# A change to a kernel

A Trainium2 kernel in raw Bass. Each change is traced through the code before it is run; then its result is given, and at the end why.

## The inputs

From the reference program:

~~~python
D_MODEL = 2048
BATCH = 1
SEQ = 256
DEPTH = 1
HEAD_DIM = 128
LRU_BLOCKS = 6
LRU_BD = 128
LRU_W = LRU_BLOCKS * LRU_BD
LRU_C = 8.0
CONV_W = 4
SWA_HEADS = 6
SWA_W = SWA_HEADS * HEAD_DIM
DILATED_PATTERNS = ((128, 1), (512, 4), (2048, 16))
SB_HEADS = 4
SB_W = SB_HEADS * HEAD_DIM
MIX_W = LRU_W + SWA_W + SB_W
IN_W = 2 * LRU_W + 3 * SWA_W + 3 * SB_W
Q_BLOCK = 128
REL_BUCKETS = 32
REL_MAX_DIST = 2048
PEER_HEADS = 8
PEER_NKEYS = 128
PEER_EXPERTS = PEER_NKEYS * PEER_NKEYS
PEER_DQ = 256
PEER_TOPK = 16
TOK_BLOCK = 128
NEG_INF = -1e30
EPS = 1e-6
kernel_name = "hybrid_lru_dilated_stickbreak_peer_block"
_drawn_inputs = setup_inputs
def setup_inputs(seed: int = 0) -> dict:
    key = jax.random.key(seed)
    ks = jax.random.split(key, 24)
    D = D_MODEL
    f32 = jnp.float32
    def nrm(k, shape, s):
        return jax.random.normal(k, shape, f32) * s
    u = jax.random.uniform(ks[13], (DEPTH, LRU_W), f32, minval=0.9, maxval=0.999)
    sig = u ** (1.0 / LRU_C)
    lam = jnp.log(sig) - jnp.log1p(-sig)
    return {
        "x": nrm(ks[0], (BATCH, SEQ, D), 1.0),
        "c": nrm(ks[1], (BATCH, D), 1.0),
        "w_mod": nrm(ks[2], (DEPTH, D, 6 * D), 0.5 * D ** -0.5),
        "b_mod": nrm(ks[3], (DEPTH, 6 * D), 0.02),
        "norm_mix": 1.0 + nrm(ks[4], (DEPTH, D), 0.02),
        "norm_ffn": 1.0 + nrm(ks[5], (DEPTH, D), 0.02),
        "w_in": nrm(ks[6], (DEPTH, D, IN_W), D ** -0.5),
        "conv_w": nrm(ks[7], (DEPTH, CONV_W, LRU_W), CONV_W ** -0.5),
        "conv_b": nrm(ks[8], (DEPTH, LRU_W), 0.02),
        "lru_w_rec": nrm(ks[9], (DEPTH, LRU_BLOCKS, LRU_BD, LRU_BD), LRU_BD ** -0.5),
        "lru_b_rec": nrm(ks[10], (DEPTH, LRU_W), 0.02),
        "lru_w_in": nrm(ks[11], (DEPTH, LRU_BLOCKS, LRU_BD, LRU_BD), LRU_BD ** -0.5),
        "lru_b_in": nrm(ks[12], (DEPTH, LRU_W), 0.02),
        "lru_lambda": lam,
        "rel_bias": nrm(ks[14], (REL_BUCKETS, SWA_HEADS), 0.1),
        "gnorm_lru": 1.0 + nrm(ks[15], (DEPTH, LRU_W), 0.02),
        "gnorm_swa": 1.0 + nrm(ks[16], (DEPTH, SWA_W), 0.02),
        "gnorm_sb": 1.0 + nrm(ks[17], (DEPTH, SB_W), 0.02),
        "w_out": nrm(ks[18], (DEPTH, MIX_W, D), MIX_W ** -0.5),
        "peer_wq": nrm(ks[19], (DEPTH, D, PEER_HEADS * PEER_DQ), D ** -0.5),
        "peer_subkeys": nrm(ks[20], (DEPTH, PEER_HEADS, 2, PEER_NKEYS, PEER_DQ // 2), (PEER_DQ // 2) ** -0.5),
        "peer_u": nrm(ks[21], (DEPTH, PEER_EXPERTS, D), D ** -0.5),
        "peer_v": nrm(ks[22], (DEPTH, PEER_EXPERTS, D), 1.0),
        "final_norm": 1.0 + nrm(ks[23], (D,), 0.02),
    }
def setup_inputs(seed=0):
    import zlib
    import numpy as np
    out = dict(_drawn_inputs(seed))
    spreads = {}
    factors = {'norm_mix': 3.73,
     'conv_b': 2.819,
     'lru_b_rec': 31.574,
     'lru_b_in': 24.613,
     'rel_bias': 3.337,
     'gnorm_lru': 96.27,
     'gnorm_swa': 99.625,
     'gnorm_sb': 124.255,
     'final_norm': 23.201,
     'norm_ffn': 18.718}
    for name, (base, spread) in spreads.items():
        noise = np.random.default_rng([zlib.crc32(name.encode()), seed]).standard_normal(out[name].shape)
        drawn = base * np.exp(spread * noise) if base else spread * noise
        out[name] = jnp.asarray(drawn.astype(out[name].dtype))
    for name, factor in factors.items():
        out[name] = (out[name] * factor).astype(out[name].dtype)
    return out
~~~

## The kernel

This version passes the check below. Parts that the changes do not touch are left out, as marked.

~~~python
from contextlib import ExitStack
import concourse.bass as bass
import numpy as np
from concourse import mybir
P = 128
F32 = mybir.dt.float32
F32R = mybir.dt.float32r
I32 = mybir.dt.int32
U32 = mybir.dt.uint32
ALU = mybir.AluOpType
ACT = mybir.ActivationFunctionType
AX = mybir.AxisListType
T = 256
TT = T // P
D = 2048
KD = D // P
# ... lines 17 to 27 left out
NB = 128
XA, QC, KC, VC, QB, KB, VB, GA, NZ = 0, 6, 10, 14, 18, 24, 30, 36, 42
N_OUT = NZ
N_WQ = N_OUT + KD
N_U = N_WQ + KD
W_RING = 4
N_SLAB = KD
# ... lines 35 to 37 left out
M_G2 = M_C2 + KD
M_ALL = M_G2 + KD
M_RING0 = 6
M_RING = 4
M_MID = 36
OUT_ORDER = (*range(12, 16), *range(0, 12))
LAST = 3
G2_RING = 2
# ... lines 46 to 51 stand in the diff
V_RING = 8
# ... lines 53 to 60 stand in the diff
_at = 0
for _name, _n in (("c", KD), ("norm_mix", KD), ("norm_ffn", KD), ("b_mod", 6 * KD),
                  ("conv_w", CONV_W * LRU_N), ("conv_b", LRU_N), ("b_rec", LRU_N), ("b_in", LRU_N),
# ... lines 64 to 68 left out
N_CST = 2 * P
MIX = {"after": (0, P), "strict": (P, T), "bar": (P + T, T), "times": (P + 2 * T, T)}
N_MIX = P + 3 * T
N_SHIFT = T + P
class Steps:
    def __init__(self, engine, sem):
        self.engine, self.sem, self.n = engine, sem, 0
    def did(self, ins):
        ins.then_inc(self.sem, 1)
        self.n += 1
# ... lines 79 to 85 stand in the diff
            return ctx.enter_context(nc.semaphore(name))
        base = (nc.sbuf_base + 31) // 32 * 32
        size = (nc.sbuf_usable_end - base) // 4 - 8
        ctx.enter_context(nc.sbuf_tensor("slab", [P, size], F32))
        def at(name, kb, shape, dt=F32):
            assert kb * 256 + int(np.prod(shape)) <= size, name
            return nc.alloc_sbuf_tensor_at(name, [P, *shape], dt, offset=base + int(kb * 1024))
# ... lines 93 to 96 left out
        modv = at("modv", 3.5, [6, KD])
# ... lines 98 to 101 left out
        wraw = at("wraw", 13.5, [W_RING, KD, P])
# ... lines 103 to 154 left out
        top_v = at("top_v", k, [TT, HC, TOPK]); k += 2
        top_i = at("top_i", k, [TT, HC, TOPK], U32); k += 2
        top_f = at("top_f", k, [TT, HC, TOPK]); k += 2
        best_i = at("best_i", k, [PEER_H, TOPK], I32); k += 0.5
        half_i = at("half_i", k, [PEER_H, TOPK], I32); k += 0.5
# ... lines 160 to 186 stand in the diff
        def banks(b, *shape):
            n = int(np.prod(shape))
            flat = ps[:, b:b + (n + 511) // 512, :].rearrange("p a b -> p (a b)")[:, 0:n]
            names = "abcd"[:len(shape)]
            if len(shape) == 1:
                return flat
            return flat.rearrange(f"p ({' '.join(names)}) -> p {' '.join(names)}",
                                  **{names[i]: shape[i] for i in range(1, len(shape))})
# ... lines 195 to 200 left out
        ps_bo = banks(2, SB_H, T)
        ps_l1, ps_l0 = banks(5, SWA_H, T), banks(3, SWA_H, P)
        ps_pt0, ps_pt1 = banks(3, SWA_H, P), banks(5, 2, SWA_H, P)
        ps_so = banks(2, SWA_H, T)
        ps_ssq = [banks(5, 2, T)[:, 0], banks(5, 2, T)[:, 1], banks(6, T)]
        ps_sc = [banks(2 + i, TT, P) for i in range(4)]
# ... lines 207 to 213 stand in the diff
            a, w = PAR[name]
            return par_sb[:, a + i:a + i + (w - i if n is None else n)]
        def mixcol(name, i=0):
            a, w = MIX[name]
            return mix_sb[:, a + i:a + w]
        ident, iota = cst_sb[:, 0:P], cst_sb[:, P:2 * P]
# ... lines 220 to 229 left out
        def mod_tile(m):
            if m < M_G1:
                slot = m % M_RING0
                return (mod_first[:, slot] if slot < 4 else mod_ring[slot - 4][:]), s_m0[slot], (m // M_RING0 + 1) * 16
            slot, turn = m % M_RING, (m - M_G1) // M_RING
# ... lines 235 to 248 stand in the diff
            return slice(u * 512, (u + 1) * 512)
        def tile_of(tensor, i):
            return tensor[:, bass.ds(i, 1)].rearrange("p o t -> p (o t)")
        s_par, s_cst, s_mix, s_rel, s_lruw, s_subk, s_res = (sem(n) for n in (
            "par_loaded", "cst_loaded", "mix_loaded", "rel_loaded", "lru_weights_loaded", "subkeys_loaded", "res_loaded"))
        s_x = [sem(f"x_loaded{q}") for q in range(4)]
        s_w = [sem(f"w_loaded{i}") for i in range(W_RING)]
# ... lines 256 to 262 stand in the diff
        s_sq, s_ssq, s_ms, s_root = sem("squared"), sem("square_sums"), sem("mean_squares"), sem("roots")
        s_coef, s_h = sem("coef_ready"), sem("h_lo_tiles")
        s_csd, s_csb = sem("silu_row_stored"), sem("silu_row_back")
        s_g1d, s_g1, s_g2d, s_g2, s_fn = (sem("g1_stored"), sem("g1_row_loaded"), sem("g2_stored"),
                                          sem("g2_row_loaded"), sem("final_norm_loaded"))
        s_mg2 = [sem(f"g2_mod_loaded{i}") for i in range(G2_RING)]
        s_yhi, s_ylo, s_ohi, s_olo = sem("y_hi_tiles"), sem("y_lo_tiles"), sem("out_w_hi"), sem("out_w_lo")
        s_omm, s_x1, s_droot, s_xt = (sem("out_row_quarters"), sem("x1_quarters"), sem("root_diagonal"),
# ... lines 271 to 275 left out
        s_modacc, s_modv, s_acc = sem("mod_tiles_added"), sem("mod_parts"), sem("slab_banks_done")
        s_wmm, s_wev = sem("chunk_products"), sem("chunks_evacuated")
# ... lines 278 to 289 left out
        s_gx, s_ge, s_pk, s_pkt, s_pkr = (sem("gate_shifted"), sem("gate_exp"), sem("picks_ready"),
                                          sem("picks_transposed"), sem("picks_read"))
        s_hot, s_gmm, s_gev = sem("one_hots"), sem("gates_spread"), sem("gates_staged")
        s_hps, s_hrow, s_gidx, s_used, s_pact = (sem("h_rows_in_psum"), sem("h_rows"), sem("row_numbers"),
# ... lines 294 to 299 stand in the diff
        s_vmm = sem("v_block_products")
        s_x2, s_o, s_st = sem("x2_quarters"), sem("out_rows"), sem("out_stored")
        block = ctx.enter_context(nc.Block())
        def stretch(engine, n0, n1, body, per=4):
            if n1 - n0 >= 2 * per:
# ... lines 305 to 314 left out
        def _(sp):
            sp.dma_start(par_sb[:], par).then_inc(s_par, 16)
            sp.dma_start(cst_sb[:], cst).then_inc(s_cst, 16)
            for q in range(4):
                sp.dma_start(x0[:, 4 * q:4 * q + 4], xT[:, 4 * q:4 * q + 4]).then_inc(s_x[q], 16)
            sp.dma_start(shifts_sb[0:BUCKETS], shifts).then_inc(s_rel, 16)
            sp.dma_start(relb_sb[0:BUCKETS], relb).then_inc(s_rel, 16)
            def load_mod(m):
                tile, loaded, _ = mod_tile(m)
                sp.dma_start(tile, wmod[m]).then_inc(loaded, 16)
            def load_w(slot, n):
                sp.dma_start(wraw[:, slot], wst[bass.ds(n, 1)].rearrange("o p k c -> (o p) k c")).then_inc(s_w[slot], 16)
# ... lines 327 to 331 left out
            for m in range(M_RING0, M_G1):
                sp.wait_ge(s_modacc, m - M_RING0 + 1)
                load_mod(m)
            sp.wait_ge(s_modacc, M_G1 - 2)
            sp.dma_start(mix_sb[:], mixc).then_inc(s_mix, 16)
            for m in range(M_G1, M_G1 + M_RING):
                load_mod(m)
            sp.dma_start(lw[:], lruw).then_inc(s_lruw, 16)
            for m in range(M_G1 + M_RING, M_G2):
                sp.wait_ge(s_modacc, m - M_RING + 1)
                load_mod(m)
            sp.wait_ge(s_ms, 3)
            sp.dma_start(x1[:], xrow).then_inc(s_res, 16)
            sp.wait_ge(s_wmm, N_OUT + 2)
            sp.dma_start(subk_sb[:], subk).then_inc(s_subk, 16)
            for n in range(N_WQ - LAST, N_WQ):
                sp.wait_ge(s_wmm, n + 1)
                load_w(n % W_RING, n + W_RING)
            sp.wait_ge(s_x1, 4 * TT)
            sp.dma_start(res_dram, x1[:]).then_inc(s_spill, 16)
            with sp.Fori(0, (NB - W_RING) // W_RING) as i:
                for j in range(W_RING):
                    n = N_U + W_RING + j
                    sp.wait_ge(s_wmm, i * W_RING + (n - W_RING + 1))
                    load_w(n % W_RING, i * W_RING + n)
            for m in range(NB):
# ... lines 358 to 364 stand in the diff
            for half in range(2):
                cols = slice(half * (D // 2), (half + 1) * (D // 2))
                sp.wait_ge(s_o, 2 * half + 2)
                sp.dma_start(out[:, 0, cols], x2[:, 0, cols]).then_inc(s_st, 16)
                sp.wait_ge(s_o1, 2 * half + 2)
                sp.dma_start(out[:, 1, cols], xf[:, cols]).then_inc(s_st, 16)
            sp.wait_ge(s_st, 64)
        @block.tensor
        def _(pe):
            mm = nc.tensor.matmul
# ... lines 375 to 379 left out
            def chunk(j, n, i, k, src=hid, between=None, tiles=None, free=None, low=0):
                pe.wait_ge(s_wev, n - 1 if free is None else free)
                pe.wait_ge(s_w[j], turns(i, k, W_RING) * 16)
                for kk in range(KD):
# ... lines 384 to 386 left out
                    if kk == KD - 1:
                        r.then_inc(s_wmm, 1)
# ... lines 389 to 411 left out
            for kk in range(N_SLAB):
                pe.wait_ge(s_w[kk % W_RING], (kk // W_RING + 1) * 16)
# ... lines 414 to 419 left out
                r.then_inc(s_wmm, 1)
            chunk(16 % 4, 16, 0, 16, free=2)
            chunk(17 % 4, 17, 0, 17, free=4)
            def turn_values(first, rounds):
                for g, (z0, h0) in enumerate(rounds):
                    for i in range(4):
                        tt, h = first[g][i]
# ... lines 427 to 457 left out
            for h in range(SB_H):
                mm(ps_bo[:, h, :], vs[:, 0, SWA_H + h, :], e0[:, h, :], start=True, stop=False, skip_group_check=True)
                r = mm(ps_bo[:, h, P:T], vs[:, 1, SWA_H + h, :], e1[:, h, :], start=False, stop=True,
                       skip_group_check=True)
# ... lines 462 to 498 left out
            def out_quarter(s, h, u):
                k_, rows = OUT_ORDER[s], slice(h * P, (h + 1) * P)
# ... lines 501 to 534 left out
            for u in range(4):
                for s in range(KD - LAST, KD):
                    r = out_quarter(s, 1, u)
                    if u == 3 and s < KD - 1:
                        r.then_inc(s_wmm, 1)
                r.then_inc(s_omm, 1)
            for h in range(TT):
                pe.wait_ge(s_droot, h + 1)
                for b in range(4):
                    for i in range(4):
# ... lines 545 to 547 left out
                        if h == 0 and kk == 0:
                            r.then_inc(s_wmm, 1)
                    r.then_inc(s_xt, 1)
            pe.wait_ge(s_subk, 16)
            def scores(hc):
                pe.wait_ge(s_wev, N_WQ + hc + 1)
# ... lines 554 to 559 left out
            def split_chunk(hc):
# ... lines 561 to 563 left out
                pe.wait_ge(s_wev, n - 1)
# ... lines 565 to 568 left out
                r.then_inc(s_wmm, 1)
# ... lines 570 to 579 left out
            def turn_picks(tt):
                pe.wait_ge(s_pk, tt + 1)
# ... lines 582 to 588 left out
            for b in range(4):
                for i in range(4):
                    r = flip(ps[:, 4 + b, i * P:(i + 1) * P], h32[:, 4 * b + i, 0:P], ident)
                r.then_inc(s_hps, 1)
            for b in range(2, EARLY):
                u_chunk((N_U + b) % 4, N_U + b, 0, N_U + b)
# ... lines 595 to 601 stand in the diff
                pe.wait_ge(s_hot, n + 1)
                if n >= HOT_RING:
                    pe.wait_ge(s_gev, n - HOT_RING + 1)
                for t in range(GT):
                    r = mm(ps_spread[r_][:, t, :], hot_a[:, r_, t, :], hot_b[:, r_, t, :], start=True, stop=True)
# ... lines 607 to 616 left out
            def v_ready(m):
                pe.wait_ge(s_v[m % V_RING], (m // V_RING + 1) * 16)
                pe.wait_ge(s_p0, m // BATCH + 1)
            def v_tile(m, kk):
                return mm(ps_y[kk], v_slot(m)[:, kk * P:(kk + 1) * P], p0[:, m, :], start=(m == 0 and kk % 3 == 0),
                          stop=(m == NB - 1), skip_group_check=True)
            pe.wait_ge(s_gev, SPREADS)
            for m in range(NB - LAST_V):
                v_ready(m)
# ... lines 626 to 637 stand in the diff
            for j in range(len(Y_BANKS)):
                for m in range(NB - LAST_V, NB):
                    for kk in range(3 * j, min(3 * j + 3, KD)):
                        r = v_tile(m, kk)
                r.then_inc(s_ybank, 1)
# ... lines 643 to 648 stand in the diff
                    y_rows(1)
            y_rows(2)
            y_rows(3)
        @block.scalar
        def _(act):
# ... lines 654 to 664 left out
            A(csil_row[:], ps_csil.rearrange("p k c -> p (k c)"), ACT.Copy).then_inc(s_csrow, 1)
# ... lines 666 to 670 left out
            A(rel_rows[:], ps[:, 0:SWA_H, 0:N_SHIFT], ACT.Copy).then_inc(s_relrow, 1)
            def load_w(slot, n):
                act.dma_start(wraw[:, slot], wst[bass.ds(n, 1)].rearrange("o p k c -> (o p) k c")).then_inc(s_w[slot], 16)
            def multiplied(j, n, i, k):
                act.wait_ge(s_wmm, n + 1)
# ... lines 676 to 685 left out
            for n in range(N_SLAB):
# ... lines 687 to 690 left out
                A(z[:, n], ps_acc[n], ACT.Copy).then_inc(s_wev, 1)
            def evac(j, n, i, k):
                multiplied(j, n, i, k)
                A(tile_of(z, n if k < GA else n - GA), ps_w[k % 2], ACT.Copy).then_inc(s_wev, 1)
            stretch(act, 16, 18, evac)
            def values(first, m):
                for g in range(m):
                    act.wait_ge(s_vt, first + g + 1)
                    if first == 0:
                        A(vs[:, g, SWA_H:], ps_vt[g], ACT.Copy).then_inc(s_vev, 1)
                    elif g == 0:
                        A(vs[:, 0, 0:4], ps_vt[0], ACT.Copy).then_inc(s_vev, 1)
                    elif g == 1:
                        own.did(A(vs[:, 0, 4:6], ps_vt[1][:, 0:2], ACT.Copy))
                        A(vs[:, 1, 0:2], ps_vt[1][:, 2:4], ACT.Copy).then_inc(s_vev, 1)
                    else:
                        A(vs[:, 1, 2:6], ps_vt[2], ACT.Copy).then_inc(s_vev, 1)
# ... lines 708 to 763 left out
            def out_hi(s):
                slot = (N_OUT + s) % W_RING
# ... lines 766 to 789 left out
            def square_row(tile, sums, ready, q, done=0, col=None):
                col = q if col is None else col
                act.wait_ge(ready, q + 1)
                if done + q:
                    act.wait_ge(s_sqk, done + q)
                A(row_sq[:], tile, ACT.Square, accum_out=sums[:, col:col + 1]).then_inc(s_sqk, 1)
# ... lines 796 to 800 left out
            act.wait_ge(s_modv, 2)
            act.wait_ge(s_coef, KD + 1)
            def h_tiles(h):
                for b in range(4):
                    act.wait_ge(s_xt, 4 * h + b + 1)
                    for i in range(4):
# ... lines 807 to 809 left out
                        if h:
                            r.then_inc(s_wev, 1)
# ... lines 812 to 814 left out
            for kk in range(KD):
                act.wait_ge(s_wev, N_OUT + kk + 1)
                A(h_hi[:, kk, :], h32[:, kk, :], ACT.Copy).then_inc(s_hhi, 1)
            def score_out(hc):
# ... lines 819 to 821 left out
                A(score[:, :, hc, :], ps_sc[hc % 4], ACT.Copy).then_inc(s_scr, 1)
            def chunk_hi(hc):
                slot = (N_WQ + hc) % W_RING
                act.wait_ge(s_w[slot], turns(0, N_WQ + hc, W_RING) * 16)
                A(chi[:, (hc - 2) % 4], wraw[:, slot], ACT.Copy).then_inc(s_chi, 1)
            chunk_hi(2)
            for hc in range(HC):
# ... lines 829 to 831 left out
                A(qry[:, hc % 4, :], ps_w[hc % 2], ACT.Copy).then_inc(s_wev, 1)
                if hc:
                    score_out(hc - 1)
                if hc + 3 < HC:
# ... lines 836 to 844 stand in the diff
            for b in range(4):
                act.wait_ge(s_hps, b + 1)
                A(hrow[:, quarter(b)], banks(4 + b, 512), ACT.Copy).then_inc(s_hrow, 1)
            def picks_out(tt):
                act.wait_ge(s_pkt, tt + 1)
                A(picks[:, :, tt * P:(tt + 1) * P], ps_spread[tt][:, 0:3], ACT.Copy).then_inc(s_pkr, 1)
            for b in range(2, EARLY):
# ... lines 852 to 857 stand in the diff
                    A(pick_t[:, tt, 2], pick_t[:, tt, 2], ACT.Exp).then_inc(s_ge, 1)
            picks_out(1)
            def gates_out(n):
                act.wait_ge(s_gmm, n + 1)
                A(p0[:, :, n * GT:(n + 1) * GT], ps_spread[n % HOT_RING].rearrange("p t b -> p b t"),
                  ACT.Copy).then_inc(s_gev, 1)
            for b in range(EARLY, HELD):
                lo, hi = spreads_of(b)
                gates_out(lo)
                gelu(b)
# ... lines 868 to 892 stand in the diff
            act.wait_ge(s_g2d, 16)
            act.dma_start(g2row[:], gain_dram[1:2].to_broadcast([P, D])).then_inc(s_g2, 16)
            def y_out(j):
                n = min(3, KD - 3 * j)
                act.wait_ge(s_ybank, j + 1)
                A(ysb[:, 3 * j:3 * j + n, N1:T], ps[:, Y_BANKS[j], 0:n * N0].rearrange("p (k t) -> p k t", t=N0),
                  ACT.Copy).then_inc(s_ysb, 1)
# ... lines 900 to 902 left out
            act.wait_ge(s_yzero, 1)
# ... lines 904 to 912 left out
            for u in range(4):
                act.wait_ge(s_xf, u + 1)
                A(xf[:, quarter(u)], xf[:, quarter(u)], ACT.Copy, scale=row_mean2[:, 1:2]).then_inc(s_o1, 1)
        @block.vector
        def _(dve):
# ... lines 918 to 935 left out
            def row_root(sums, means, h, first):
                dve.wait_ge(s_sqk, first + 4 * h + 4)
                m_ = means[:, h:h + 1]
                own.did(V.tensor_reduce(m_, sums[:, 4 * h:4 * h + 4], AX.X, ALU.add)); own.settle()
                V.tensor_scalar(m_, m_, 1.0 / D, EPS, ALU.mult, ALU.add).then_inc(s_ms, 1)
# ... lines 941 to 950 left out
            V.tensor_tensor(diag[:], ident.unsqueeze(1).to_broadcast([P, KD, P]),
                            csil.unsqueeze(2).to_broadcast([P, KD, P]), ALU.mult).then_inc(s_diag, 1)
            own.did(V.tensor_scalar(scale1, pcol("b_mod", KD, KD), 1.0, None, ALU.add))
            def add_mods(m0, m1):
                for m in range(m0, m1):
                    tile, loaded, count = mod_tile(m)
                    dve.wait_ge(loaded, count)
                    V.scalar_tensor_tensor(tile, tile, 1.0, csil_row[:], ALU.mult, ALU.mult,
                                           accum_out=mod_sum[:, m:m + 1]).then_inc(s_modacc, 1)
            def part_done(part, m0):
                dve.wait_ge(s_modacc, m0 + KD)
                V.tensor_tensor(modv[:, part, :], mod_sum[:, m0:m0 + KD], pcol("b_mod", part * KD, KD),
                                ALU.add).then_inc(s_modv, 1)
# ... lines 964 to 985 left out
            e, s_, s2, acc = tiny[1], tiny[2], tiny[3], tiny[4]
# ... lines 987 to 1089 left out
            def out_lo(s):
                slot = (N_OUT + s) % W_RING
# ... lines 1092 to 1125 left out
            for q in range(8):
# ... lines 1127 to 1130 left out
                V.tensor_tensor(x1[:, h, quarter(u)], x1[:, h, quarter(u)], row_tmp[:, u % 2], ALU.add).then_inc(s_x1, 1)
# ... lines 1132 to 1151 left out
            def chunk_lo(hc):
                slot = (N_WQ + hc) % W_RING
# ... lines 1154 to 1169 left out
            for tt in range(TT):
# ... lines 1171 to 1181 left out
                for c in range(2):
# ... lines 1183 to 1186 left out
                    own.settle()
                    own.did(V.tensor_copy(half_f[:], half_i[:])); own.settle()
# ... lines 1189 to 1205 stand in the diff
                r_ = n % HOT_RING
                if n >= HOT_RING:
                    dve.wait_ge(s_gmm, n - HOT_RING + 1)
                t0 = N1 + n * GT
                V.tensor_tensor(hot_a[:, r_], iota.unsqueeze(1).to_broadcast([P, GT, P]),
                                picks[:, 0, t0:t0 + GT].unsqueeze(2).to_broadcast([P, GT, P]), ALU.is_equal)
                for t in range(GT):
# ... lines 1213 to 1261 stand in the diff
                    dve.wait_ge(s_csb, 16)
# ... lines 1263 to 1288 stand in the diff
                    V.tensor_tensor(x2[:, h, quarter(u)], x2[:, h, quarter(u)], banks(2 * u + h, 512), ALU.add).then_inc(s_x2, 1)
                dve.wait_ge(s_x2, 2 * u + 2)
                V.tensor_tensor(xf[:, quarter(u)], x2[:, 1, quarter(u)], fnrow[:, quarter(u)], ALU.mult).then_inc(s_xf, 1)
            dve.wait_ge(s_sqk, 8 * TT)
            own.did(V.tensor_reduce(row_mean2, row_sum2.rearrange("p (h u) -> p h u", u=4), AX.X, ALU.add)); own.settle()
            V.tensor_scalar(row_mean2, row_mean2, 1.0 / D, EPS, ALU.mult, ALU.add).then_inc(s_ms, 1)
# ... lines 1295 to 1301 left out
        def _(pool):
            pool.wait_ge(s_relrow, 1)
            pool.wait_ge(s_wmm, N_SLAB - 1)
            pool.dma_start(rel_dram.rearrange("h (p e) -> p h e", p=P), rel_rows[:]).then_inc(s_reld, 16)
# ... lines 1306 to 1308 left out
            pool.dma_start(silu_dram, csil_row[0:1, :]).then_inc(s_csd, 16)
            pool.wait_ge(s_modv, 1)
            pool.dma_start(gain_dram[0:1].rearrange("o (k p) -> p (o k)", p=P), modv[:, 2, :],
                           allow_slow_non_contiguous=True).then_inc(s_g1d, 16)
# ... lines 1313 to 1329 stand in the diff
    return np.where(dist < exact, dist, np.minimum(large, BUCKETS - 1))
def constants():
    p = np.arange(P)[:, None]
    cst = np.zeros((P, N_CST + N_MIX), np.float32)
# ... lines 1334 to 1339 left out
    put("strict", p < np.arange(T)[None, :])
    dist = p + P - np.arange(T)[None, :]
    times = sum(((dist >= 0) & (dist % d == 0) & (dist <= w)).astype(np.float32) for w, d in PATTERNS)
    put("times", times)
    put("bar", np.where(times > 0, 0.0, NEG_INF))
# ... lines 1345 to 1350 stand in the diff
    import concourse.bacc as bacc
    from concourse.bass_utils import run_bass_kernel_spmd
    A = np.asarray
    def cols(v):
        return A(v).reshape(-1, P).T
    par = np.concatenate([cols(c), cols(norm_mix), cols(norm_ffn), cols(b_mod), cols(conv_w),
                          cols(conv_b), cols(lru_b_rec), cols(lru_b_in), cols(lru_lambda), cols(gnorm_lru),
                          cols(gnorm_swa), cols(gnorm_sb)], axis=1)
    cst, mixc, shifts = constants()
# ... lines 1360 to 1365 left out
    wst = np.concatenate([slabs, w_in0[N_SLAB:], A(w_out)[0].reshape(KD, P, KD, P)[[*OUT_ORDER]], chunks(A(peer_wq)[0]), u_blocks], axis=0)
    wm = A(w_mod)[0].T.reshape(6, KD, P, D)
    first = np.stack([wm[1], wm[0]], axis=1).reshape(2 * KD, P, D)
    wmod = np.concatenate([first, wm[2], wm[3], wm[4], wm[5]], axis=0)
    arrays = {
# ... lines 1371 to 1374 left out
        "cst": cst,
        "mixc": mixc,
        "shifts": shifts,
        "relb": A(rel_bias),
        "wmod": wmod,
# ... lines 1380 to 1397 stand in the diff
~~~

## The check

Each version is built for the chip and then run in the instruction-level simulator with its race detector on. The run must end, and the outputs must be finite and agree with the reference within bounds. A version can fail by a data race, a semaphore race, a deadlock, NaN or inf, wrong values, a read of memory that it has not written, or a refusal by the build. The simulator fills memory that was never written with NaN and refuses most reads of bytes that still belong to an earlier tile. The race detector takes semaphore waits and drains, with what follows from them, as order. Queue order serves between TensorE's matmuls and transposes, except in the row-tile case below; on another engine it does not order a compute instruction's write after an earlier compute instruction's read, whatever the distance. It also counts as data races, when nothing orders them, two engines on one PSUM bank and 32-partition quadrant, reads included; two matmuls from different row tiles of one tiling mode into one bank and quadrant; and two Pool instructions in which different Q7 cores both read or both write the same 16 partitions, the cores being counted from each operand's start partition. A wait on an engine's compute instruction covers its earlier compute instructions. Most reads of SBUF or PSUM bytes last written under another tensor's name are refused, padding included.

## Change 1, to the kernel above

~~~diff
--- before.py
+++ after.py
@@ -46,6 +46,13 @@
 N1 = 96
 N0 = T - N1
 PICKS = PEER_H * TOPK
+REP = 4
+SET_T = P // REP
+SETS = N1 // SET_T
+SET_G = PICKS // REP
+TAKES = (("u", 0), ("u", 1), ("v", 0), ("u", 2), ("v", 1), ("v", 2))
+N_TAKES = len(TAKES) * SET_G
+ACT_RING = 24
 EARLY = 20
 HELD = 48
 BATCH = 8
@@ -53,8 +60,11 @@
 LAST_V = 4
 GT = 4
 SPREADS = N0 // GT
-HOT_RING = 4
-S0_DOTS = 30
+HOT_RING = 3
+S0_TAKES = 36
+U_TAKES = (1,) * 6 + (7, 7, 7, 7, 7, 6, 6, 5, 4, 4)
+V_TAKES = N_TAKES - S0_TAKES - sum(U_TAKES)
+G2_TAKE = 136
 Y_BANKS = tuple(range(2, 8))
 assert HELD % BATCH == 0 and NB % BATCH == 0 and N0 % GT == 0
 PAR = {}
@@ -79,7 +89,7 @@
         return self.n
     def settle(self, n=None):
         self.engine.wait_ge(self.sem, self.n if n is None else n)
-def hybrid_block(nc, xT, xrow, fnorm, par, cst, mixc, shifts, relb, wmod, wst, lruw, subk, utab, vtab, rel_dram, res_dram, silu_dram, gain_dram, out):
+def hybrid_block(nc, xT, xrow, fnorm, par, cst, mixc, shifts, relb, wmod, wst, lruw, subk, sel, utab, vtab, hrow_dram, rel_dram, res_dram, silu_dram, gain_dram, out):
     ctx = ExitStack()
     with ctx:
         def sem(name):
@@ -160,27 +170,30 @@
         half_f = at("half_f", k, [PEER_H, TOPK]); k += 0.5
         pick_t = at("pick_t", k, [TT, 3, PEER_H, TOPK]); k += 3
         assert k <= 157.5
-        gidx = at("gidx", 4.25, [PICKS], I32)
-        gate_row = at("gate_row", 4.75, [PICKS])
-        dots = at("dots", 5.25, [PICKS])
-        pact = at("pact", 5.75, [PICKS])
-        gidx_f = at("gidx_f", 6.25, [PICKS])
-        hrow = at("hrow", 173.5, [D])
+        sel_sb = at("sel_sb", 4.25, [SETS, P])
+        gidx_f = at("gidx_f", 5.75, [PICKS])
+        gidx = at("gidx", 6.25, [SETS, SET_G], I32)
+        gate_rep = at("gate_rep", 6.625, [SETS, SET_G])
+        dots = at("dots", 7, [SETS, SET_G])
+        pact = at("pact", 7.375, [SETS, SET_G])
+        hrow = at("hrow", 189.5, [D])
+        hrep = at("hrep", 173.5, [SETS, D])
+        yacc = at("yacc", 173.5, [SETS, D])
         act_u = at("act_u", 45.5, [HELD, N0])
-        hot_a = at("hot_a", 181.5, [HOT_RING, GT, P])
-        hot_b = at("hot_b", 205.5, [HOT_RING, GT, P])
+        hot_a = at("hot_a", 189.5, [HOT_RING, GT, P])
+        hot_b = at("hot_b", 213.5, [HOT_RING, GT, P])
         p0 = at("p0", 77.5, [NB, N0])
-        gat = [at(f"gat{i}", 189.5 + 8 * i, [D]) for i in range(3)]
-        yacc = at("yacc", 181.5, [D])
-        vmore = at("vmore", 45.5, [V_RING - W_RING, D])
-        csil_back = at("csil_back", 157.5, [D])
-        g2_ring = [at(f"g2_ring{i}", 165.5 + 8 * i, [D]) for i in range(G2_RING)]
-        x2 = at("x2", 77.5, [TT, D])
-        g2row = at("g2row", 93.5, [D])
-        fnrow = at("fnrow", 101.5, [D])
-        diag_g2 = at("diag_g2", 109.5, [KD, P])
-        ysb = at("ysb", 117.5, [KD, T])
-        xf = at("xf", 133.5, [D])
+        gat = [at(f"gat{i}", kb, [D]) for i, kb in enumerate((197.5, 205.5, 61.5, 69.5))]
+        vmore = [at(f"vmore{i}", kb, [D]) for i, kb in enumerate((45.5, 53.5, 157.5, 165.5))]
+        csil_back = at("csil_back", 77.5, [D])
+        g2_ring = [at(f"g2_ring{i}", 85.5 + 8 * i, [D]) for i in range(G2_RING)]
+        ysb = at("ysb", 77.5, [KD, T])
+        xf = at("xf", 93.5, [D])
+        x2 = at("x2", 101.5, [TT, D])
+        g2row = at("g2row", 117.5, [D])
+        fnrow = at("fnrow", 125.5, [D])
+        diag_g2 = at("diag_g2", 133.5, [KD, P])
+        sel_back = at("sel_back", 141.5, [SETS, P])
         def p0_free(kb):
             return -(-int((kb - 77.5) * 256) // N0)
         ps = ctx.enter_context(nc.psum_tensor("ps", [P, 8, 512], F32))
@@ -207,7 +220,10 @@
         ps_spread = [banks(4 + i, GT, P) for i in range(HOT_RING)]
         ps_y = [ps[:, Y_BANKS[kk // 3], (kk % 3) * N0:(kk % 3 + 1) * N0] for kk in range(KD)]
         ps_u = [ps[:, i, 0:N0] for i in range(2)]
+        ps_rep = banks(6, SETS, 2, P)
         row_banks = ((0, 1, 6, 7), (2, 3, 4, 5))
+        def act_slot(b):
+            return b if b < HELD else (b - HELD) % ACT_RING
         def spreads_of(b):
             return ((b - EARLY) * SPREADS // (HELD - EARLY), (b - EARLY + 1) * SPREADS // (HELD - EARLY))
         def pcol(name, i=0, n=None):
@@ -235,14 +251,17 @@
             return mod_ring[slot][:], s_m[slot], (turn + 1) * 16
         def v_slot(m):
             j = m % V_RING
-            return row_of(wraw, (N_U + j) % W_RING) if j < W_RING else vmore[:, j - W_RING]
+            return row_of(wraw, (N_U + j) % W_RING) if j < W_RING else vmore[j - W_RING][:]
         def gather_slot(g):
-            n0 = S0_DOTS
-            slot, turn = (g % 2, g // 2) if g < n0 else ((g - n0) % 3, (g - n0) // 3)
-            if g >= n0 and slot < 2:
-                turn += n0 // 2
-            before = g - 2 if g < n0 + 2 else (None if g == n0 + 2 else g - 3)
-            return slot, (turn + 1) * 16, (before if before is None or before >= 0 else None)
+            if g < S0_TAKES:
+                return g % 2, (g // 2 + 1) * 16, (g - 2 if g >= 2 else None)
+            slot, turn = (g - S0_TAKES) % 4, (g - S0_TAKES) // 4
+            if slot < 2:
+                return slot, (S0_TAKES // 2 + turn + 1) * 16, (g - 4 if turn else g - 2)
+            return slot, (turn + 1) * 16, (g - 4 if turn else None)
+        def taken(g):
+            kind, s = TAKES[g // SET_G]
+            return kind, s, g % SET_G
         def row_of(tensor, slot):
             return tensor[:, slot].rearrange("p k c -> p (k c)")
         def quarter(u):
@@ -256,7 +275,7 @@
         s_m0 = [sem(f"first_mod_loaded{i}") for i in range(M_RING0)]
         s_m = [sem(f"mod_loaded{i}") for i in range(M_RING)]
         s_v = [sem(f"v_loaded{i}") for i in range(V_RING)]
-        s_gat = [sem(f"rows_gathered{i}") for i in range(3)]
+        s_gat = [sem(f"rows_gathered{i}") for i in range(4)]
         s_spill, s_back = sem("x1_stored"), sem("x1_loaded")
         s_dve, s_act = sem("dve_steps"), sem("act_steps")
         s_ones, s_silu_e, s_lam = sem("ones_set"), sem("silu_exp"), sem("lambda_steps")
@@ -294,6 +313,9 @@
                                                  sem("gathers_used"), sem("row_weights_gelu"))
         s_p0, s_ybank, s_ysb, s_yzero, s_dg2, s_yrow = (sem("weight_batches"), sem("y_banks_done"), sem("y_banks_copied"),
                                                         sem("y_low_columns_zero"), sem("g2_diagonal"), sem("y_rows_in_psum"))
+        s_sel, s_selb, s_gidxf, s_rep, s_grep, s_hrowd, s_hrep, s_yg = (
+            sem("selection_loaded"), sem("selection_back_loaded"), sem("row_numbers_float"), sem("numbers_spread"),
+            sem("gates_by_row"), sem("h_rows_stored"), sem("h_rows_by_set"), sem("row_sums_times_g2"))
         s_xf, s_rstd2, s_o1 = sem("x2_times_norm"), sem("last_rstd"), sem("second_rows_out")
         s_hhi, s_h1 = sem("h_hi_tiles"), sem("h1_tiles")
         s_chi, s_clo = sem("chunk_hi_halves"), sem("chunk_lo_halves")
@@ -358,7 +380,8 @@
                 if m < W_RING:
                     sp.wait_ge(s_wmm, N_U + NB - W_RING + m + 1)
                 elif m < V_RING:
-                    sp.wait_ge(s_p0, NB // BATCH)
+                    if m == W_RING:
+                        sp.wait_ge(s_p0, NB // BATCH)
                 else:
                     sp.wait_ge(s_vmm, m - V_RING + 1)
                 sp.dma_start(v_slot(m), vnat[:, m, :]).then_inc(s_v[m % V_RING], 16)
@@ -595,7 +618,16 @@
                 if b == EARLY - 7:
                     pe.wait_ge(s_hrow, 4)
                     turn_picks(0)
+                    pe.wait_ge(s_sel, 16)
+                    pe.wait_ge(s_gidxf, 1)
+                    for s_ in range(SETS):
+                        mm(ps_rep[:, s_, 0], sel_sb[:, s_], gidx_f[:], start=True, stop=True, skip_group_check=True)
+                        r = mm(ps_rep[:, s_, 1], sel_sb[:, s_], pick_t[:, 0, 2].rearrange("p h k -> p (h k)"),
+                               start=True, stop=True, skip_group_check=True)
+                    r.then_inc(s_rep, 1)
             turn_picks(1)
+            pe.wait_ge(s_gidx, REP)
+            pe.wait_ge(s_grep, REP)
             pe.wait_ge(s_pkr, 2)
             def spread(n):
                 r_ = n % HOT_RING
@@ -626,12 +658,18 @@
                 for kk in range(KD):
                     r = v_tile(m, kk)
                 r.then_inc(s_vmm, 1)
+            def row_sums(u):
+                for s_ in range(SETS):
+                    pe.wait_ge(s_yg, s_ + 1 if s_ < SETS - 1 else SETS + u)
+                    mm(banks(2 * u, 512), sel_back[:, s_], yacc[:, s_, quarter(u)], start=(s_ == 0), stop=False,
+                       skip_group_check=True)
             def y_rows(u):
                 pe.wait_ge(s_ysb, min(6, (4 * u + 3) // 3 + 1))
+                row_sums(u)
                 for h in range(TT):
                     for i in range(4):
                         r = mm(ps[:, 2 * u + h, i * P:(i + 1) * P], ysb[:, 4 * u + i, h * P:(h + 1) * P],
-                               diag_g2[:, 4 * u + i, :], start=True, stop=True)
+                               diag_g2[:, 4 * u + i, :], start=(h > 0), stop=(h > 0 or i == 3), skip_group_check=True)
                     r.then_inc(s_yrow, 1)
             for m in range(NB - LAST_V, NB):
                 v_ready(m)
@@ -643,6 +681,7 @@
                 if j == 2:
                     pe.wait_ge(s_dg2, 1)
                     pe.wait_ge(s_yzero, 1)
+                    pe.wait_ge(s_selb, 16)
                     pe.wait_ge(s_wev, N_U + NB)
                     y_rows(0)
                 if j == 3:
@@ -836,9 +875,9 @@
                     chunk_hi(hc + 3)
             def gelu(b):
                 if b >= HELD and b % BATCH == 0:
-                    act.wait_ge(s_p0, (b - HELD) // BATCH + 1)
+                    act.wait_ge(s_p0, (b - (HELD if b < HELD + ACT_RING else ACT_RING)) // BATCH + 1)
                 act.wait_ge(s_wmm, N_U + b + 1)
-                A(act_u[:, b % HELD, :], ps_u[b % 2], ACT.Gelu_apprx_tanh).then_inc(s_wev, 1)
+                A(act_u[:, act_slot(b), :], ps_u[b % 2], ACT.Gelu_apprx_tanh).then_inc(s_wev, 1)
             gelu(0)
             score_out(HC - 1)
             gelu(1)
@@ -852,6 +891,10 @@
                 gelu(b)
                 if b == EARLY - 7:
                     picks_out(0)
+                    act.wait_ge(s_rep, 1)
+                    for r_ in range(REP):
+                        rows = slice(r_ * SET_T, (r_ + 1) * SET_T)
+                        A(gate_rep[rows], ps_rep[rows, :, 1, r_ * SET_G:(r_ + 1) * SET_G], ACT.Copy).then_inc(s_grep, 1)
                 if b in (8, 15):
                     tt = b // 9
                     act.wait_ge(s_gx, tt + 1)
@@ -868,25 +911,31 @@
                 if hi - lo > 1:
                     gates_out(lo + 1)
             def row_gelu(c):
-                act.wait_ge(s_used, (c + 1) * (PICKS // 2))
-                cols = slice(c * (PICKS // 2), (c + 1) * (PICKS // 2))
-                A(pact[0:N1, cols], dots[0:N1, cols], ACT.Gelu_apprx_tanh).then_inc(s_pact, 1)
+                act.wait_ge(s_used, (TAKES.index(("u", c)) + 1) * SET_G)
+                A(pact[:, c], dots[:, c], ACT.Gelu_apprx_tanh).then_inc(s_pact, 1)
             for b in range(HELD, NB):
                 gelu(b)
-                if b == NB - 3 * BATCH - 1:
+                if b == HELD + BATCH:
                     row_gelu(0)
-            row_gelu(1)
+                if b == NB - 3 * BATCH:
+                    row_gelu(1)
+            row_gelu(2)
             own.did(A(unused, ones[:, 0:1], ACT.Sqrt))
             act.wait_ge(s_csd, 16)
-            act.wait_ge(s_wmm, N_U + NB)
+            act.wait_ge(s_vmm, p0_free(85.5))
             act.dma_start(csil_back[:], silu_dram.to_broadcast([P, D])).then_inc(s_csb, 16)
             for m in range(KD):
                 if m >= G2_RING:
                     act.wait_ge(s_modacc, M_G2 + m - G2_RING + 1)
+                else:
+                    act.wait_ge(s_vmm, p0_free(93.5 + 8 * m))
                 act.dma_start(g2_ring[m % G2_RING][:], wmod[M_G2 + m]).then_inc(s_mg2[m % G2_RING], 16)
-            act.wait_ge(s_vmm, p0_free(109.5))
-            act.dma_start(x2[:], res_dram).then_inc(s_back, 16)
-            act.dma_start(fnrow[:], fnorm.to_broadcast([P, D])).then_inc(s_fn, 16)
+                if m == KD - 4:
+                    act.wait_ge(s_vmm, p0_free(133.5))
+                    act.dma_start(x2[:], res_dram).then_inc(s_back, 16)
+                    act.dma_start(fnrow[:], fnorm.to_broadcast([P, D])).then_inc(s_fn, 16)
+            act.wait_ge(s_vmm, p0_free(143))
+            act.dma_start(sel_back[:], sel[:, 1]).then_inc(s_selb, 16)
             act.wait_ge(s_modv, 4)
             act.dma_start(gain_dram[1:2].rearrange("o (k p) -> p (o k)", p=P), modv[:, 5, :],
                           allow_slow_non_contiguous=True).then_inc(s_g2d, 16)
@@ -1189,17 +1238,19 @@
                     own.did(V.tensor_tensor(e4, iota4, half_f[:].unsqueeze(3).to_broadcast(quad), ALU.is_equal)); own.settle()
                     own.did(V.tensor_tensor(e4, e4, tf[:, :, c].unsqueeze(2).to_broadcast(quad), ALU.mult)); own.settle()
                     own.did(V.tensor_reduce(pick_t[:, tt, c], e4, AX.X, ALU.add)); own.settle()
+                if tt == 1:
+                    dve.wait_ge(s_rep, 1)
+                    for r_ in range(REP):
+                        rows = slice(r_ * SET_T, (r_ + 1) * SET_T)
+                        V.tensor_copy(gidx[rows], ps_rep[rows, :, 0, r_ * SET_G:(r_ + 1) * SET_G]).then_inc(s_gidx, 1)
                 dve.wait_ge(s_ge, tt + 1)
                 tot = stat[:, 8:8 + PEER_H]
                 own.did(V.tensor_reduce(tot, gate, AX.X, ALU.add)); own.settle()
                 own.did(V.reciprocal(tot, tot)); own.settle()
                 V.tensor_tensor(gate, gate, tot.unsqueeze(2).to_broadcast(tri), ALU.mult).then_inc(s_pk, 1)
                 if tt == 0:
-                    first, second, weight = (pick_t[:, 0, c].rearrange("p h k -> p (h k)") for c in range(3))
-                    own.did(V.scalar_tensor_tensor(gidx_f[:], first, float(NB), second, ALU.mult, ALU.add)); own.settle()
-                    V.tensor_copy(gidx[:], gidx_f[:]).then_inc(s_gidx, 1)
-                    dve.wait_ge(s_pk, 1)
-                    own.did(V.tensor_copy(gate_row[:], weight))
+                    first, second = (pick_t[:, 0, c].rearrange("p h k -> p (h k)") for c in range(2))
+                    V.scalar_tensor_tensor(gidx_f[:], first, float(NB), second, ALU.mult, ALU.add).then_inc(s_gidxf, 1)
             dve.wait_ge(s_pkr, 2)
             own.settle()
             def one_hots(n):
@@ -1213,49 +1264,43 @@
                     b, g = (picks[:, i, t0 + t:t0 + t + 1] for i in (1, 2))
                     r = V.tensor_scalar(hot_b[:, r_, t, :], iota, b, g, ALU.is_equal, ALU.mult)
                 r.then_inc(s_hot, 1)
-            def dot(k):
-                slot, count, _ = gather_slot(k)
+            def take(g):
+                kind, s_, k = taken(g)
+                slot, count, _ = gather_slot(g)
+                if kind == "u":
+                    if k == 0:
+                        dve.wait_ge(s_hrep, 64 if s_ < 2 else 128)
+                    dve.wait_ge(s_gat[slot], count)
+                    V.scalar_tensor_tensor(gat[slot][:], gat[slot][:], 1.0, hrep[:, s_], ALU.mult, ALU.mult,
+                                           accum_out=dots[:, s_, k:k + 1]).then_inc(s_used, 1)
+                    return
                 if k == 0:
-                    dve.wait_ge(s_hrow, 4)
-                dve.wait_ge(s_gat[slot], count)
-                V.scalar_tensor_tensor(gat[slot][0:N1], gat[slot][0:N1], 1.0, hrow[0:N1], ALU.mult, ALU.mult,
-                                       accum_out=dots[0:N1, k:k + 1]).then_inc(s_used, 1)
-            def row_weights(c):
-                cols = slice(c * (PICKS // 2), (c + 1) * (PICKS // 2))
-                dve.wait_ge(s_pact, c + 1)
-                own.did(V.tensor_tensor(pact[0:N1, cols], pact[0:N1, cols], gate_row[0:N1, cols], ALU.mult)); own.settle()
-            def add_row(k):
-                g = PICKS + k
-                slot, count, _ = gather_slot(g)
+                    dve.wait_ge(s_pact, s_ + 1)
+                    dve.wait_ge(s_used, g)
+                    own.did(V.tensor_tensor(pact[:, s_], pact[:, s_], gate_rep[:, s_], ALU.mult))
+                    own.did(V.memset(yacc[:, s_], 0.0)); own.settle()
                 dve.wait_ge(s_gat[slot], count)
                 if k:
                     dve.wait_ge(s_used, g)
-                V.scalar_tensor_tensor(yacc[0:N1], gat[slot][0:N1], pact[0:N1, k:k + 1], yacc[0:N1], ALU.mult,
+                V.scalar_tensor_tensor(yacc[:, s_], gat[slot][:], pact[:, s_, k:k + 1], yacc[:, s_], ALU.mult,
                                        ALU.add).then_inc(s_used, 1)
             def weights(i):
                 dve.wait_ge(s_wev, N_U + (i + 1) * BATCH)
-                blocks, held = slice(i * BATCH, (i + 1) * BATCH), i * BATCH % HELD
+                blocks, held = slice(i * BATCH, (i + 1) * BATCH), act_slot(i * BATCH)
                 V.tensor_tensor(p0[:, blocks, :], act_u[:, held:held + BATCH, :], p0[:, blocks, :], ALU.mult).then_inc(s_p0, 1)
+            dve.wait_ge(s_hrowd, 16)
             done = 0
             for n in range(SPREADS):
                 one_hots(n)
-                while done < (n + 1) * S0_DOTS // SPREADS:
-                    dot(done)
+                while done < (n + 1) * S0_TAKES // SPREADS:
+                    take(done)
                     done += 1
             dve.wait_ge(s_gev, SPREADS)
             for i in range(NB // BATCH):
-                if i < HELD // BATCH:
-                    until = S0_DOTS + 2 * (i + 1)
-                else:
-                    n0, steps = S0_DOTS + 2 * (HELD // BATCH), (NB - HELD) // BATCH
-                    until = n0 + (PICKS - n0) * (i - HELD // BATCH + 1) // steps
-                if i < HELD // BATCH:
-                    weights(i)
-                while done < until:
-                    dot(done)
+                weights(i)
+                for _ in range(U_TAKES[i]):
+                    take(done)
                     done += 1
-                if i >= HELD // BATCH:
-                    weights(i)
             def add_g2(m):
                 slot, turn = m % G2_RING, m // G2_RING
                 if m == 0:
@@ -1263,26 +1308,28 @@
                 dve.wait_ge(s_mg2[slot], (turn + 1) * 16)
                 V.scalar_tensor_tensor(g2_ring[slot][:], g2_ring[slot][:], 1.0, csil_back[:], ALU.mult, ALU.mult,
                                        accum_out=mod_sum[:, M_G2 + m:M_G2 + m + 1]).then_inc(s_modacc, 1)
-            own.did(V.memset(yacc[:], 0.0)); own.settle()
-            row_weights(0)
-            row_weights(1)
-            for k in range(PICKS):
-                add_row(k)
-                if k % 6 == 5 and k // 6 < KD:
-                    add_g2(k // 6)
-                if k == 6 * KD:
-                    part_done(5, M_G2)
-                    dve.wait_ge(s_modv, 4)
-                    dve.wait_ge(s_vmm, p0_free(141.5))
-                    V.tensor_tensor(diag_g2[:], ident.unsqueeze(1).to_broadcast([P, KD, P]),
-                                    modv[:, 5, :].unsqueeze(2).to_broadcast([P, KD, P]), ALU.mult).then_inc(s_dg2, 1)
-                    V.memset(ysb[:, :, 0:N1], 0.0).then_inc(s_yzero, 1)
-            dve.wait_ge(s_used, 2 * PICKS)
+            m = 0
+            for g in range(done, N_TAKES):
+                take(g)
+                if g >= G2_TAKE and (g - G2_TAKE) % 3 == 0 and m < KD:
+                    add_g2(m)
+                    m += 1
+                    if m == KD:
+                        part_done(5, M_G2)
+                        dve.wait_ge(s_modv, 4)
+                        dve.wait_ge(s_vmm, p0_free(141.5))
+                        V.tensor_tensor(diag_g2[:], ident.unsqueeze(1).to_broadcast([P, KD, P]),
+                                        modv[:, 5, :].unsqueeze(2).to_broadcast([P, KD, P]), ALU.mult).then_inc(s_dg2, 1)
+                        V.memset(ysb[:, :, 0:N1], 0.0).then_inc(s_yzero, 1)
             dve.wait_ge(s_g2, 16)
+            for s_ in range(SETS - 1):
+                V.tensor_tensor(yacc[:, s_], yacc[:, s_], g2row[:], ALU.mult).then_inc(s_yg, 1)
+            dve.wait_ge(s_used, N_TAKES)
+            for u in range(4):
+                V.tensor_tensor(yacc[:, SETS - 1, quarter(u)], yacc[:, SETS - 1, quarter(u)], g2row[:, quarter(u)],
+                                ALU.mult).then_inc(s_yg, 1)
             dve.wait_ge(s_back, 16)
             dve.wait_ge(s_fn, 16)
-            own.did(V.tensor_tensor(yacc[:], yacc[:], g2row[:], ALU.mult)); own.settle()
-            own.did(V.tensor_tensor(x2[:, 0], x2[:, 0], yacc[:], ALU.add)); own.settle()
             for u in range(4):
                 for h in range(TT):
                     dve.wait_ge(s_yrow, 2 * u + h + 1)
@@ -1313,17 +1360,28 @@
             pool.wait_ge(s_g1d, 16)
             pool.wait_ge(s_ya, 1)
             pool.dma_start(g1row[:], gain_dram[0:1].to_broadcast([P, D])).then_inc(s_g1, 16)
-            pool.wait_ge(s_wmm, N_U)
-            pool.wait_ge(s_gidx, 1)
-            for g in range(2 * PICKS):
+            pool.wait_ge(s_x1, 4 * TT)
+            pool.dma_start(sel_sb[:], sel[:, 0]).then_inc(s_sel, 16)
+            pool.wait_ge(s_hrow, 4)
+            pool.dma_start(hrow_dram, hrow[0:N1]).then_inc(s_hrowd, 16)
+            pool.wait_ge(s_hrowd, 16)
+            by_set = hrow_dram.rearrange("(s t) d -> t s d", t=SET_T)
+            for r_ in range(REP):
+                pool.dma_start(hrep[r_ * SET_T:(r_ + 1) * SET_T, 0:2], by_set[:, 0:2]).then_inc(s_hrep, 16)
+            pool.wait_ge(s_gidx, REP)
+            for g in range(N_TAKES):
+                kind, s_, k = taken(g)
                 slot, _, held = gather_slot(g)
-                if g == S0_DOTS + 2:
+                if g == S0_TAKES:
                     pool.wait_ge(s_gmm, SPREADS)
-                elif held is not None:
+                    for r_ in range(REP):
+                        pool.dma_start(hrep[r_ * SET_T:(r_ + 1) * SET_T, 2], by_set[:, 2]).then_inc(s_hrep, 16)
+                if held is not None:
                     pool.wait_ge(s_used, held + 1)
-                k = g % PICKS
-                pool.indirect_dma_start(out=gat[slot][0:N1], out_offset=None, in_=utab if g < PICKS else vtab,
-                                        in_offset=bass.IndirectOffsetOnAxis(ap=gidx[0:N1, k:k + 1], axis=0)).then_inc(s_gat[slot], 16)
+                elif g >= S0_TAKES:
+                    pool.wait_ge(s_p0, HELD // BATCH)
+                pool.indirect_dma_start(out=gat[slot][:], out_offset=None, in_=utab if kind == "u" else vtab,
+                                        in_offset=bass.IndirectOffsetOnAxis(ap=gidx[:, s_, k:k + 1], axis=0)).then_inc(s_gat[slot], 16)
 def t5_bucket(dist):
     exact = BUCKETS // 2
     large = exact + (np.log(np.maximum(dist, 1) / exact) / np.log(MAX_DIST / exact) * (BUCKETS - exact)).astype(np.int32)
@@ -1345,6 +1403,14 @@
     dist = T - 1 - np.arange(N_SHIFT)
     shifts = ((t5_bucket(np.maximum(dist, 0))[None, :] == np.arange(BUCKETS)[:, None]) & (dist >= 0)[None, :])
     return cst[:, :N_CST], cst[:, N_CST:], shifts.astype(np.float32)
+def selections():
+    fan = np.zeros((P, 2, SETS, P), np.float32)
+    for s in range(SETS):
+        for r in range(REP):
+            for t in range(SET_T):
+                fan[s * SET_T + t, 0, s, r * SET_T + t] = 1.0
+                fan[r * SET_T + t, 1, s, s * SET_T + t] = 1.0
+    return fan
 def kernel(x, c, w_mod, b_mod, norm_mix, norm_ffn, w_in, conv_w, conv_b, lru_w_rec, lru_b_rec, lru_w_in, lru_b_in,
            lru_lambda, rel_bias, gnorm_lru, gnorm_swa, gnorm_sb, w_out, peer_wq, peer_subkeys, peer_u, peer_v,
            final_norm):
@@ -1380,18 +1446,20 @@
         "wst": wst,
         "lruw": np.stack([A(lru_w_rec)[0], A(lru_w_in)[0]]).transpose(2, 0, 1, 3),
         "subk": A(peer_subkeys)[0].reshape(HC, P, P).transpose(2, 0, 1),
+        "sel": selections(),
         "utab": A(peer_u)[0],
         "vtab": A(peer_v)[0],
     }
     arrays = {k: np.ascontiguousarray(v) for k, v in arrays.items()}
     nc = bacc.Bacc("TRN2", target_bir_lowering=False, num_devices=1, dynamic_dma_scratch_size=4096)
     aps = {k: nc.dram_tensor(k, v.shape, mybir.dt.from_np(v.dtype), kind="ExternalInput").ap() for k, v in arrays.items()}
+    hrow = nc.dram_tensor("hrow_dram", (N1, D), F32, kind="Internal").ap()
     rel = nc.dram_tensor("rel_dram", (SWA_H, P * N_SHIFT), F32, kind="Internal").ap()
     kept = nc.dram_tensor("x1_dram", (P, TT, D), F32, kind="Internal").ap()
     silu = nc.dram_tensor("silu_dram", (1, D), F32, kind="Internal").ap()
     gain = nc.dram_tensor("gain_dram", (2, D), F32, kind="Internal").ap()
     out = nc.dram_tensor("out", (P, TT, D), F32, kind="ExternalOutput").ap()
-    hybrid_block(nc, **aps, rel_dram=rel, res_dram=kept, silu_dram=silu, gain_dram=gain, out=out)
+    hybrid_block(nc, **aps, hrow_dram=hrow, rel_dram=rel, res_dram=kept, silu_dram=silu, gain_dram=gain, out=out)
     r = run_bass_kernel_spmd(nc, [arrays], core_ids=[0])
     y = r.results[0]["out"]
     return y.transpose(1, 0, 2).reshape(1, T, D)
~~~

### Trace

1. The hunks, in order.
- Constants: `SET_T`=32, `SETS`=3, `SET_G`=32, `N_TAKES`=192, `HOT_RING` 4 to 3, `S0_TAKES`=36, `ACT_RING`=24, `U_TAKES`.
- SBUF: new `sel_sb`, `gate_rep`, `hrep`, `sel_back`; `gidx`, `dots`, `pact`, `yacc` by set; four `gat` tiles; many tail tiles moved.
- `ps_rep` in banks 6 and 7; `act_slot`, `gather_slot`, `taken`; new semaphores.
- SP: the V load wait is issued once.
- PE: spreading matmuls, waits on `s_gidx` and `s_grep`, `row_sums` into the `y_rows` banks.
- ACT: new `gelu` waits, `gate_rep` copies, `row_gelu` for three sets, moved tail loads.
- DVE: `gidx` copies, `take`, changed schedule, `yacc` multiplied by g2.
- Pool: selection load, h rows through DRAM, 192 gathers.
- Host: `selections()`, `hrow_dram`.

2. Small tiles. `sel_sb` is 3*128*4 = 1536 bytes, 4.25 to 5.75 KiB. `gidx_f` ends at 6.25. The four by-set tiles are 384 bytes each and end at 6.625, 7, 7.375 and 7.75. They are disjoint among themselves. The owner of 6.75 to 7.75 is on left-out lines, so nothing is concluded from it.

3. Large tiles. `hrep` covers 173.5 to 197.5, `gat0` and `gat1` run to 213.5, and `hot_b` is 3*4*128*4 = 6144 bytes, ending at 219.5 KiB = 224768 bytes. With 224 KiB active and `dynamic_dma_scratch_size=4096`, 220 KiB = 225280 bytes may remain, less 32 bytes for the `- 8` and any base. The margin is about 480 bytes. The base is not printed, so a refusal is possible but not shown.

4. Does `hot_a` overwrite `hrow` at 189.5 too early? DVE executes `dve.wait_ge(s_hrowd, 16)` before the first `one_hots`, and the DRAM store has then read `hrow`. Pool also waits for `s_hrowd` before reading `hrow_dram`. Set 2 of `hrep`, at 189.5 to 197.5, is loaded after `s_gmm` reaches 40. Those accesses are ordered.

5. `hrep` counts. Four DMAs give 64, covering sets 0 and 1, and four more give 128. The second group is issued after `s_gmm` reaches 40. That needs the last one-hot, which follows take(34); the waits for 64 belong to takes 0 and 32. Full totals are waited for.

6. `ps_rep`: `banks(6, SETS, 2, P)` holds 768 floats. Sets 0 and 1 fill bank 6 (0 to 511), and set 2 lies in bank 7 (512 to 767). PE writes after `s_hrow` reaches 4, so ACT has read the h rows from banks 4 to 7. The last matmul increments `s_rep`. PE completion follows program order, so value 1 covers all six.

7. Who reads `ps_rep`? ACT, after `gelu(13)` and `picks_out(0)`, runs `act.wait_ge(s_rep, 1)` and then four copies `A(gate_rep[rows], ps_rep[rows, :, 1, ...]...)`. DVE, in `if tt == 1:`, runs `dve.wait_ge(s_rep, 1)` and then four `V.tensor_copy(gidx[rows], ps_rep[rows, :, 0, ...])`.
- For r_=0 both read partitions 0 to 31, banks 6 and 7.
- For r_=3 both read partitions 96 to 127, banks 6 and 7.
The columns differ (plane 1 against plane 0), but the Trainium skill's PSUM page says that ScalarE and VectorE reads of one bank and quadrant collide even at disjoint columns.

8. Is there an order between those readers? ACT's group increments `s_grep`; its printed waits are on PE only. DVE's group increments `s_gidx`, awaited by PE and Pool only. DVE waits for `s_ge` at tt+1 = 2 after its copies, which cannot order them later than ACT's. In the other direction, ACT issues its copies at b=13 after nothing except `s_rep`; its wait on `s_gx` at b=15 comes after them. The left-out DVE lines that could order the copies lie before the `s_rep` wait; they could have ACT results from before b=13, not `s_grep`, a semaphore introduced by this diff and absent there. Thus the two groups are released by the same increment with nothing between them. This is an unordered same-bank, same-quadrant pair on every schedule.

9. `act_u` reuse. Block 48 takes slot 0 after `s_p0`>=1, and block 64 takes slot 16 after 3. Block 72 takes slot 0 after (72-24)//8+1 = 7, so weights(6) has read block 48. Block 120 takes slot 0 after 13, so weights(12) has read blocks 96 to 103. The ring holds.

10. Gather schedule. The spread phase does takes 0 to 35. Gather 36 uses slot 0 after take 34, and gather 37 slot 1 after take 35. Gather 38 has slot 2, turn 0 and `held` None, so Pool runs `pool.wait_ge(s_p0, HELD // BATCH)`, value 6. This guards `gat2` at 61.5, inside `act_u` (45.5 to 75.5, slots 25.6 up).
DVE: weights(0), take(36), `s_p0`=1; weights(1), take(37), 2; weights(2), value 3, then take(38), which waits for `s_gat[2]`>=16. Only gather 38 can raise it, and Pool needs 6. Weights(3) to weights(5) stand behind take(38) on DVE. This is a closed cycle, certain as well.

11. Later places, briefly. `U_TAKES` sums to 66, so `done` would be 102 and 90 takes would remain. G2 steps start at 136 and the sixteenth falls at 181, within 191. `row_sums(0)` starts bank 0 and leaves the group open; the h=0 transposes then add with start=False, while h=1 uses its own bank. `sel_back` maps partition r*32+t to s*32+t, the inverse of the fan-out. The gathers use indices converted from float to int32, and `gidx` is written on all 128 partitions.

12. Ranking. The collision of step 8 comes when `s_rep` is raised, around u block 13, well before the first spread. The cycle of step 10 is met only after all 40 spreads and weights(2). Both are certain from the printed lines; the build margin of step 3 is only possible. The expected first report is the PSUM bank race between ACT's `gate_rep` reads and DVE's `gidx` reads. A detector that let this pair by would leave the run to hang at take(38).

Verdict before the run: it fails with a data race (chance of passing: 3 in 100).

### Result

The version failed with a data race.

~~~text
PsumBankConflict: PSUM bank conflict (core 0): DVE READ(ps) and the earlier Activation READ(ps) both use PSUM bank 6, partitions 0-31, and nothing orders them: the earlier instruction is Activation instruction #343 and engine DVE is only synchronized with Activation instructions through #339.
Prior Instruction I-7085 : ACT Activation wait:S[numbers_spread]>=1 out=[dt.float32@gate_rep_130_set:[[96, 32], [1, 96]]] in=[dt.float32@ps_set+3200:[[4096, 32], [256, 3], [1, 32]], 0, 1, 0] func=ActivationFunctionType.Copy  update:S[gates_by_row]++1
Current Instruction I-8483 : DVE TensorCopy wait:S[numbers_spread]>=1 out=[dt.int32@gidx_129_set:[[96, 32], [1, 96]]] in=[dt.float32@ps_set+3072:[[4096, 32], [256, 3], [1, 32]]]  update:S[row_numbers]++1
~~~

## Trying a fix

Steps 7 and 8 found it: Activation #343 (I-7085) reads plane 1 and DVE I-8483 plane 0 of `ps_rep`, bank 6, partitions 0-31, both after `numbers_spread` reaches 1. DVE must wait for `s_grep`. Step 10's cycle at `take(38)` is mended in `U_TAKES` too.

~~~diff
--- before.py
+++ after.py
@@ -63,5 +63,5 @@
 HOT_RING = 3
 S0_TAKES = 36
-U_TAKES = (1,) * 6 + (7, 7, 7, 7, 7, 6, 6, 5, 4, 4)
+U_TAKES = (1, 1, 0, 0, 0, 4) + (7, 7, 7, 7, 7, 6, 6, 5, 4, 4)
 V_TAKES = N_TAKES - S0_TAKES - sum(U_TAKES)
 G2_TAKE = 136
@@ -1241,4 +1241,5 @@
                 if tt == 1:
                     dve.wait_ge(s_rep, 1)
+                    dve.wait_ge(s_grep, REP)
                     for r_ in range(REP):
                         rows = slice(r_ * SET_T, (r_ + 1) * SET_T)
~~~

`s_grep` at 4 covers all four ACT reads, which need only `s_rep`, so the new wait closes no printed cycle. Gathers 36 and 37 need no `s_p0`; take 38 now follows `weights(5)`, which brings it to 6. The sum stays 66, so later takes keep their places. The left-out owners of 6.75 to 7.75 KiB and of the early `hrep` bytes remain the main risk. Chance of passing: 72 in 100.

The patched version passed the check.

The run confirms that the patched version passes the check; it was not run on a chip. The patch cures the fault and gives up the overlap of the two read groups. `U_TAKES` moves three takes, 38 to 40, behind `weights(5)`, where take 41 already stood; no run was made without that hunk, so no run shows that it was needed. "which need only `s_rep`" is false: `gelu(13)` and `picks_out(0)` also wait for `s_wmm` and `s_pkt`. "DVE must wait" is too strong: separate banks would also serve.

## Why change 1 failed

The deciding rule is in the message and in the Trainium skill's PSUM page: two engines may not access one bank and 32-partition quadrant unordered, reads and disjoint columns included. Before the change `gidx` and `gate_row` were not read out of PSUM: DVE made both from `pick_t` in SBUF, in its own steps.

A chip can be harmed: the skill measured ScalarE and VectorE reads together raising `PSUM_COLLISION`, with wrong data mostly returned. Whether they overlap in time in this kernel is not run.

The trace in hindsight. The verdict before the run was right, by the right cause. Steps 7 and 8 decided it. One phrase in step 8 is false: "after nothing except `s_rep`". Before those copies, `gelu(13)` waits for `s_wmm` and `picks_out(0)` for `s_pkt`; neither orders the DVE reads first. Step 8 also rested on left-out DVE lines; the message confirms it. Step 3's doubt is settled: the version was built and ran, so the space sufficed. Step 10's cycle recounts correctly, but no run showed it. The patched version lacks it: with (1, 1, 0, 0, 0, 4), takes 36 and 37 follow weights(0) and weights(1), and take 38 follows weights(5), when `s_p0` can reach 6.

To carry over. When a change lets ScalarE and VectorE both read one PSUM result, check that one is ordered after the other's completion, directly or through other waits, wherever they share a bank and quadrant; a common wait on the matmul does not order them.
